# Attention phase: where the copies of the value sums and the broadcast reciprocals are staged between ScalarE and GpSimd, and how those staging buffers are recycled

A Trainium2 kernel in raw Bass, reviewed for correctness before it was run.

## The reference

~~~python
import jax, jax.numpy as jnp
from jax import lax
import numpy as np
D_MODEL = 1024
BATCH = 1
SEQ = 2048
DEPTH = 1
C_CONV = 512
CONV_WIDTH = 31
N_HEADS = 8
HEAD_DIM = 64
H_IDX = 8
D_IDX = 64
TOPK_MAX = 256
Q_BLOCK = 128
D_FF = 2816
N_BRANCH = 2
RMS_EPS = 1e-6
LN_EPS = 1e-5
IN_SIZES = (2 * C_CONV, N_HEADS * HEAD_DIM, HEAD_DIM, HEAD_DIM, H_IDX * D_IDX, D_IDX, H_IDX, N_BRANCH * D_MODEL)
N_IN = 2 * C_CONV + N_HEADS * HEAD_DIM + 2 * HEAD_DIM + H_IDX * D_IDX + D_IDX + H_IDX + N_BRANCH * D_MODEL
kernel_name = "hybrid_conformer_conv_dsa_gated_block"
def _rmsnorm(x, g):
    x32 = x.astype(jnp.float32)
    y = x32 * lax.rsqrt(jnp.mean(x32 * x32, axis=-1, keepdims=True) + RMS_EPS)
    return (y * g.astype(jnp.float32)).astype(x.dtype)
def _layernorm(x, g, b):
    x32 = x.astype(jnp.float32)
    mu = jnp.mean(x32, axis=-1, keepdims=True)
    xc = x32 - mu
    y = xc * lax.rsqrt(jnp.mean(xc * xc, axis=-1, keepdims=True) + LN_EPS)
    return (y * g.astype(jnp.float32) + b.astype(jnp.float32)).astype(x.dtype)
def _alibi_slopes(n):
    return jnp.exp2(-8.0 * jnp.arange(1, n + 1, dtype=jnp.float32) / n)
def _split_cols(u):
    parts, off = [], 0
    for sz in IN_SIZES:
        parts.append(u[..., off:off + sz])
        off += sz
    return parts
def _conv_module(u, conv_w, conv_b, ln_g, ln_b, w_pw_out):
    a, gt = u[..., :C_CONV], u[..., C_CONV:]
    h = a * jax.nn.sigmoid(gt)
    h = lax.conv_general_dilated(
        h, conv_w[:, None, :].astype(h.dtype), window_strides=(1,),
        padding=[(CONV_WIDTH - 1, 0)],
        dimension_numbers=('NWC', 'WIO', 'NWC'), feature_group_count=C_CONV) + conv_b
    h = jax.nn.silu(_layernorm(h, ln_g, ln_b))
    return h @ w_pw_out
def _dsa_attention(q, k, v, q_idx, k_idx, w_idx, slopes):
    B, L = q.shape[0], q.shape[1]
    topk = min(TOPK_MAX, L // 4)
    nb = L // Q_BLOCK
    def to_blocks(a):
        return jnp.moveaxis(a.reshape((B, nb, Q_BLOCK) + a.shape[2:]), 1, 0)
    s_pos = jnp.arange(L)
    gather = jax.vmap(lambda table, ii: table[ii])
    def block(xs):
        start, qb, qib, wb = xs
        t = start + jnp.arange(Q_BLOCK)
        causal = s_pos[None, :] <= t[:, None]
        rel = jax.nn.relu(jnp.einsum('bqhd,bsd->bqhs', qib, k_idx))
        score = jnp.einsum('bqh,bqhs->bqs', wb, rel).astype(jnp.float32)
        score = jnp.where(causal[None], score, -jnp.inf)
        _, idx = lax.top_k(score, topk)
        k_sel = gather(k, idx)
        v_sel = gather(v, idx)
        att = jnp.einsum('bqhd,bqkd->bhqk', qb, k_sel).astype(jnp.float32) * (HEAD_DIM ** -0.5)
        dist = (t[None, :, None] - idx).astype(jnp.float32)
        att = att - slopes[None, :, None, None] * dist[:, None]
        valid = (idx <= t[None, :, None])[:, None]
        att = jnp.where(valid, att, -jnp.inf)
        p = jax.nn.softmax(att, axis=-1).astype(v.dtype)
        return jnp.einsum('bhqk,bqkd->bqhd', p, v_sel)
    starts = jnp.arange(nb, dtype=jnp.int32) * Q_BLOCK
    out = lax.map(block, (starts, to_blocks(q), to_blocks(q_idx), to_blocks(w_idx)))
    return jnp.moveaxis(out, 0, 1).reshape(B, L, N_HEADS * HEAD_DIM)
def setup_inputs(seed: int = 0) -> dict:
    key = jax.random.key(seed)
    ks = jax.random.split(key, 20)
    f32 = jnp.float32
    def nrm(k, shape, fan_in):
        return jax.random.normal(k, shape, f32) * (fan_in ** -0.5)
    def gain(k, shape):
        return 1.0 + 0.02 * jax.random.normal(k, shape, f32)
    return {
        "x": jax.random.normal(ks[0], (BATCH, SEQ, D_MODEL), f32),
        "norm_mix": gain(ks[1], (DEPTH, D_MODEL)),
        "w_in": nrm(ks[2], (DEPTH, D_MODEL, N_IN), D_MODEL),
        "b_gate": 0.02 * jax.random.normal(ks[3], (DEPTH, N_BRANCH * D_MODEL), f32),
        "conv_w": nrm(ks[4], (DEPTH, CONV_WIDTH, C_CONV), CONV_WIDTH),
        "conv_b": 0.02 * jax.random.normal(ks[5], (DEPTH, C_CONV), f32),
        "conv_ln_g": gain(ks[6], (DEPTH, C_CONV)),
        "conv_ln_b": 0.02 * jax.random.normal(ks[7], (DEPTH, C_CONV), f32),
        "w_conv_out": nrm(ks[8], (DEPTH, C_CONV, D_MODEL), C_CONV),
        "w_attn_out": nrm(ks[9], (DEPTH, N_HEADS * HEAD_DIM, D_MODEL), N_HEADS * HEAD_DIM),
        "w_out": nrm(ks[10], (DEPTH, D_MODEL, D_MODEL), D_MODEL),
        "norm_ffn": gain(ks[11], (DEPTH, D_MODEL)),
        "w_ffn_gate": nrm(ks[12], (DEPTH, D_MODEL, D_FF), D_MODEL),
        "w_ffn_up": nrm(ks[13], (DEPTH, D_MODEL, D_FF), D_MODEL),
        "w_ffn_down": nrm(ks[14], (DEPTH, D_FF, D_MODEL), D_FF),
        "norm_final": gain(ks[15], (D_MODEL,)),
    }
def reference(x, norm_mix, w_in, b_gate, conv_w, conv_b, conv_ln_g, conv_ln_b,
              w_conv_out, w_attn_out, w_out, norm_ffn, w_ffn_gate, w_ffn_up,
              w_ffn_down, norm_final):
    B, L, _ = x.shape
    slopes = _alibi_slopes(N_HEADS)
    for layer in range(DEPTH):
        h = _rmsnorm(x, norm_mix[layer])
        u = h @ w_in[layer]
        u_conv, u_q, u_k, u_v, u_qi, u_ki, u_wi, u_g = _split_cols(u)
        y_conv = _conv_module(u_conv, conv_w[layer], conv_b[layer], conv_ln_g[layer],
                              conv_ln_b[layer], w_conv_out[layer])
        q = u_q.reshape(B, L, N_HEADS, HEAD_DIM)
        q_idx = u_qi.reshape(B, L, H_IDX, D_IDX) * (D_IDX ** -0.5)
        w_idx = u_wi * (H_IDX ** -0.5)
        y_attn = _dsa_attention(q, u_k, u_v, q_idx, u_ki, w_idx, slopes) @ w_attn_out[layer]
        g = jax.nn.sigmoid(u_g + b_gate[layer])
        merged = g[..., :D_MODEL] * y_conv + g[..., D_MODEL:] * y_attn
        x = x + merged @ w_out[layer]
        hf = _rmsnorm(x, norm_ffn[layer])
        x = x + (jax.nn.silu(hf @ w_ffn_gate[layer]) * (hf @ w_ffn_up[layer])) @ w_ffn_down[layer]
    return _rmsnorm(x, norm_final)
_drawn_inputs = setup_inputs
def setup_inputs(seed=0):
    import zlib
    import numpy as np
    out = dict(_drawn_inputs(seed))
    spreads = {}
    factors = {'b_gate': 8.0,
     'conv_b': 4.221,
     'conv_ln_g': 6.853,
     'conv_ln_b': 8.0,
     'norm_ffn': 4.074,
     'norm_final': 2.862}
    for name, (base, spread) in spreads.items():
        noise = np.random.default_rng([zlib.crc32(name.encode()), seed]).standard_normal(out[name].shape)
        drawn = base * np.exp(spread * noise) if base else spread * noise
        out[name] = __import__('jax').numpy.asarray(drawn.astype(out[name].dtype))
    for name, factor in factors.items():
        out[name] = (out[name] * factor).astype(out[name].dtype)
    return out
~~~

## The kernel before

This version failed with a data race:

~~~text
RaceCondition: Single-core race (core 0)
WRITE(TMP) without proper synchronization with prior op READ(PT) which is PE instruction #1031, but this WRITE is only synchronized with PE instructions through #1030.
Prior Instruction I-13892 :  PE Matmult wait:S[pt_ready]>=2 out=[dt.float32@PS_set+3584:[[4096, 128], [1, 256]]] in=[dt.float32r@PT_set+1024:[[2048, 128], [1, 256]], dt.float32r@VV_set:[[2048, 128], [1, 128]]] start_tensor_calc=True stop_tensor_calc=False tile_size=(128, 128) tile_position=(0, 0) 
Current Instruction I-3247 : ACT Activation wait:S[pv_psum]>=1 out=[dt.float32@TMP_set+1024:[[2048, 64], [1, 256]]] in=[dt.float32@PS_set+265216:[[4096, 64], [1, 256]], 0, 1, 0] func=ActivationFunctionType.Copy 
~~~

Parts that the change does not touch are left out, as marked.

~~~python
import concourse.bass as bass
from concourse import mybir
from concourse.bass import ds
from contextlib import ExitStack
def build_block(nc, A):
    f32, f32r = mybir.dt.float32, mybir.dt.float32r
    i32 = mybir.dt.int32
    ALU, ACT, AX = mybir.AluOpType, mybir.ActivationFunctionType, mybir.AxisListType
    P = 128
    SEQ, D = A["x"].shape[1], A["x"].shape[2]
    CC = A["conv_b"].shape[1]
    TAPS = A["conv_w"].shape[1]
    DFF = A["w_ffn_gate"].shape[2]
    HEADS, DH, TOPK = 8, 64, 256
    RMS_EPS, LN_EPS = 1e-6, 1e-5
    ROWS = 512
    GROUPS = SEQ // ROWS
    RT = ROWS // P
    KD = D // P
    KC = CC // P
    NF = DFF // P
    PARTS = [8, 8, 6]
    assert sum(PARTS) == NF
    LN_MEAN, LN_VAR = (5, 4, 4, 4), (6, 5, 5, 5)
    MASKED = -3.0e37
    BIG = 1.0e30
    COL_A, COL_GT = 0, CC
    COL_Q = 2 * CC
    COL_KV = COL_Q + HEADS * DH
    COL_QI = COL_KV + 2 * DH
    COL_KIWI = COL_QI + HEADS * DH
    COL_GA = COL_KIWI + DH + HEADS
    COL_GB = COL_GA + D
    N_CONV, N_Q, N_GATE, N_CO = 2 * KC, 2 * HEADS * DH // P, KD, KC
    A_CONV, A_Q = 0, N_CONV
    A_KV = A_Q + N_Q
    A_KIWI = A_KV + 1
    A_GB = A_KIWI + 1
    A_GA = A_GB + N_GATE
    A_CO = A_GA + N_GATE
    KEYS_FIRST = [A_KIWI, *range(A_Q + 4, A_Q + 8), *range(N_CONV), *range(A_Q, A_Q + 4), *range(A_KV, A_KV + 1),
                  *range(A_GB, A_CO + N_CO)]
    LEN = {"A": A_CO + N_CO, "C": HEADS * DH // P + KD, "F": 3 * NF}
    ORDER = [("A", 0), ("C", 0)]
# ... lines 45 to 47 left out
    BASE, TOTAL = {}, 0
# ... lines 49 to 52 left out
    PLACE = {"A": 0, "C": LEN["A"], "F": LEN["A"] + LEN["C"]}
    KEPT = sum(LEN.values())
    PHASE_OF = [ph for ph in ORDER for _ in range(LEN[ph[0]])]
    FRESH = [g == 0 for _, g in PHASE_OF]
    NTH_FRESH = [sum(FRESH[:c]) for c in range(TOTAL)]
    SLOT = [(c - BASE[PHASE_OF[c]]) % (2 if FRESH[c] else 3) for c in range(TOTAL)]
    LANDING = [sum(not FRESH[b] and SLOT[b] == SLOT[c] for b in range(c)) for c in range(TOTAL)]
# ... lines 60 to 106 left out
    IDX_UNITS = [sum(HEADS * len(units(b)) for b in blocks(g) if picks(b)) for g in range(GROUPS)]
    BITS = 31
    SPLIT = RT // 2
    COUNT_DVE, COUNT_ACT = SEQ - TOPK, SEQ
    PICKED = [sum(picks(b) for b in blocks(g)) for g in range(GROUPS)]
    x_v = A["x"][0].rearrange("(t p) d -> p t d", p=P)
    out_v = A["out"][0].rearrange("(t p) d -> p t d", p=P)
    win_v = A["w_in"][0].rearrange("(k p) n -> p k n", p=P)
    wco_v = A["w_conv_out"][0].rearrange("(k p) n -> p k n", p=P)
    wao_v = A["w_attn_out"][0].rearrange("(k p) n -> p k n", p=P)
    wout_v = A["w_out"][0].rearrange("(k p) n -> p k n", p=P)
    wg_v = A["w_ffn_gate"][0].rearrange("(k p) n -> p k n", p=P)
    wu_v = A["w_ffn_up"][0].rearrange("(k p) n -> p k n", p=P)
    wd_v = A["w_ffn_down"][0].rearrange("(k p) n -> p k n", p=P)
    gb_dram = nc.dram_tensor("gate_b_scratch", (GROUPS, P, KD, ROWS), f32, kind="Internal").ap()
    ma_dram = nc.dram_tensor("conv_branch_scratch", (GROUPS, P, KD, ROWS), f32, kind="Internal").ap()
    x1_dram = nc.dram_tensor("x1_scratch", (GROUPS, P, RT, D), f32, kind="Internal").ap()
    kept_dram = nc.dram_tensor("split_weights_scratch", (KEPT, P, 2, 1024), f32, kind="Internal").ap()
    qs_dram = nc.dram_tensor("q_scratch", (GROUPS, P, HEADS, ROWS), f32, kind="Internal").ap()
    ctx = ExitStack()
    with ctx:
        def sb(name, shape, dt):
            return ctx.enter_context(nc.sbuf_tensor(name, shape, dt))
        def region(first, second):
            with nc.sbuf_tensor(*first) as a:
                pass
            return a, sb(*second)
        def sem(name):
            return ctx.enter_context(nc.semaphore(name))
        attn, HT = region(("attn", [P, 2 * KD * ROWS], f32), ("HT", [P, 2, KD, ROWS], f32r))
        GAIN = attn[:, 6 * ROWS:8 * ROWS]
        NY = attn[:, KD * ROWS:2 * KD * ROWS].rearrange("p (t d) -> p t d", t=RT)
        att = attn[:, 0:4 * ROWS].rearrange("p (j n) -> p j n", j=4)
        rsb = attn[:, 4 * ROWS:4 * ROWS + 2 * P].rearrange("p (s n) -> p s n", s=2)
        probs, HF = region(("probs", [P, 4 * SEQ], f32), ("HF", [P, 2, KD, ROWS], f32r))
        XR, QS = region(("XR", [P, RT, D], f32), ("QS", [P, HEADS, ROWS], f32r))
        YS, QI = region(("YS", [P, RT, D], f32), ("QI", [P, HEADS, ROWS], f32r))
        DIAG = YS[:, 0, 0:2 * P].rearrange("p (t n) -> p t n", t=2)
        M = QI[:, :, :].rearrange("p (m a) n -> p m (a n)", m=2)
        ATS = QI[:, :, :].rearrange("p (m a) n -> p m a n", m=2)
        KH = sb("KH", [P, SEQ], f32r)
        KL = sb("KL", [P, SEQ], f32r)
        IH = sb("IH", [P, SEQ], f32r)
        IL = sb("IL", [P, SEQ], f32r)
        VV = sb("VV", [P, SEQ // P, 2, DH], f32r)
        WS = sb("WS", [P, 2, 2, 1024], f32r)
        RAW, W3 = region(("RAW", [P, 2, 1024], f32), ("W3", [P, 2, 1024], f32r))
        TMP, PT = region(("TMP", [P, 4, 512], f32), ("PT", [P, 2, 2, 512], f32r))
        W_SIZE = KC * (ROWS + TAPS - 1) + KC * ROWS + KD * ROWS
        W, WR = region(("W", [P, W_SIZE], f32), ("WR", [P, W_SIZE], f32r))
        XA = W[:, 0:RT * D].rearrange("p (t d) -> p t d", t=RT)
        VECTORS = (RT + 2) * D
        GW = ROWS + TAPS - 1
        GLU = W[:, 0:KC * GW].rearrange("p (c n) -> p c n", c=KC)
        ACC = W[:, KC * GW:KC * GW + KC * ROWS].rearrange("p (c n) -> p c n", c=KC)
        SWISH = [WR[:, at:at + KC * ROWS].rearrange("p (c n) -> p c n", c=KC) for at in (0, KC * GW)]
        SGA = W[:, KC * GW + KC * ROWS:].rearrange("p (c n) -> p c n", c=KD)
        XF = W[:, KC * GW + KC * ROWS:].rearrange("p (t d) -> p t d", t=RT)
        SC = W[:, 0:RT * SEQ].rearrange("p (t n) -> p t n", t=RT)
        SC0 = probs[:, 0:RT * 2 * ROWS].rearrange("p (t n) -> p t n", t=RT)[:, :, ROWS:2 * ROWS]
        GB = W[:, 0:KD * ROWS].rearrange("p (c n) -> p c n", c=KD)
        MA = W[:, KD * ROWS:2 * KD * ROWS].rearrange("p (c n) -> p c n", c=KD)
        pvb, pvl = TMP[:, 0:2, 0:3 * P], TMP[0:DH, 2:4, 0:2 * P]
        HIST = sb("HIST", [P, KC, TAPS - 1], f32)
        ident = sb("ident", [P, P], f32)
        meanm = sb("meanm", [P, P], f32)
        upper = sb("upper", [P, P], f32)
        flags, ties = region(("flags", [P, SEQ], mybir.dt.uint8), ("ties", [P, 2, 512], mybir.dt.float16))
        dist = sb("dist", [P, 512], mybir.dt.float16)
        vrow = W[0:44, VECTORS + CC:VECTORS + CC + P]
        vcol = sb("vcol", [P, 44], f32)
        cwrow = W[0:TAPS, VECTORS:VECTORS + CC]
        cw = sb("cw", [P, KC, 32], f32)
        wi = sb("wi", [P, RT, HEADS], f32)
        ssq = sb("ssq", [P, 4, 8], f32)
        m8 = sb("m8", [P, 8], f32)
        eps = sb("eps", [P, 1], f32)
        cand, flip = sb("cand", [P, RT], i32), sb("flip", [P, RT], i32)
        trial = sb("trial", [P, 32], i32)
        change, count, room = sb("change", [P, RT], i32), sb("count", [P, RT], f32), sb("room", [P, RT], f32)
        carry = sb("carry", [P, 1], f32)
        first_top = sb("first_top", [P, 2], f32)
        mx = sb("mx", [P, 4, 2], f32)
        den = sb("den", [P, 4, 2], f32)
        rs = sb("rs", [P, 2, 2], f32)
        PS = ctx.enter_context(nc.psum_tensor("PS", [P, 8, 512], f32))
        TAPSUM = PS[:, 4:8, :]
        V_MIX, V_FFN, V_BG, V_CB, V_LG, V_LB = 0, 8, 16, 32, 36, 40
        w_in_slot = [sem("w_arrived0"), sem("w_arrived1")]
        w_landed = [sem(f"split_landed{s}") for s in range(3)]
        w_kept = [sem("split_kept0"), sem("split_kept1")]
        w_hi, w_lo, w_used = sem("w_hi"), sem("w_lo"), sem("w_used")
        consts_in, consts_pool, vec_psum, vec_ready = sem("consts_in"), sem("consts_pool"), sem("vec_psum"), sem("vec_ready")
# ... lines 200 to 217 left out
        pt_psum, pt_hi, pt_ready, pt_used = sem("pt_psum"), sem("pt_hi"), sem("pt_ready"), sem("pt_used")
        rsb_ready, recip_done, pv_psum, bc_done, att_done = sem("rsb_ready"), sem("recip_done"), sem("pv_psum"), sem("bc_copied"), sem("att_done")
        at_hi, at_ready = sem("at_hi"), sem("at_ready")
        first_half_psum = sem("first_half_of_chunk_in_psum")
# ... lines 222 to 248 left out
        PAIRS = RT * HEADS // 2
# ... lines 250 to 256 left out
        PT_BASE = [sum(len(slots(a)[0]) for a in range(g)) for g in range(GROUPS)]
        def parts_of(g):
            return (g + 2) // 2
        PART_BASE = [sum(2 * PAIRS * parts_of(a) for a in range(g)) for g in range(GROUPS)]
# ... lines 261 to 270 left out
        EXP_BASE = [sum((4 if halved(a) else 2) * PAIRS for a in range(g)) for g in range(GROUPS)]
# ... lines 272 to 284 left out
        MASK_BASE = [sum((RT - 1) * (a + 1) for a in range(g)) for g in range(GROUPS + 1)]
# ... lines 286 to 289 left out
        def _(sp):
# ... lines 291 to 400 left out
            sp.wait_ge(y_out, 16 * RT * GROUPS)
        @block.gpsimd
        def _(pool):
            steps = [0]
# ... lines 405 to 408 left out
            def lo(c, slot):
                if not FRESH[c]:
                    return
                pool.wait_ge(w_hi, NTH_FRESH[c] + 1)
                nc.gpsimd.tensor_tensor(out=WS[:, slot, 1, :], in0=RAW[:, slot, :], in1=WS[:, slot, 0, :].bitcast(f32),
                                        op=ALU.subtract).then_inc(w_lo, 1)
            def lo_run(c0, n):
                for j in range(n):
                    lo(c0 + j, j % 2)
            chained(nc.gpsimd.memset(ident[:, :], 0.0))
            chained(nc.gpsimd.affine_select(out=ident[:, :], in_=ident[:, :], compare_op=ALU.not_equal, fill=1.0, base=0,
                                            pattern=[[-1, P]], channel_multiplier=1))
            nc.gpsimd.memset(meanm[:, :], 1.0 / CC)
            chained(nc.gpsimd.memset(upper[:, :], 0.0))
            nc.gpsimd.affine_select(out=upper[:, :], in_=upper[:, :], compare_op=ALU.is_ge, fill=MASKED, base=0,
                                    pattern=[[-1, P]], channel_multiplier=1).then_inc(consts_pool, 1)
            def distances(g):
                if g > 0:
                    pool.wait_ge(topk_done, g + 1)
                nc.gpsimd.iota(dist[:, :], pattern=[[1, 512]], base=0, channel_multiplier=-1,
                               allow_small_or_imprecise_dtypes=True).then_inc(dist_ready, 1)
            def finish_row(g, t, gain):
                if gain:
                    nc.gpsimd.tensor_tensor(out=NY[:, t, :], in0=NY[:, t, :], in1=GAIN, op=ALU.mult).then_inc(f_gained, 1)
                    return
                pool.wait_ge(f_rstd, g + 1)
                pool.wait_ge(gain_in, 16 * (g + 1))
                chained(nc.gpsimd.tensor_scalar(NY[:, t, :], NY[:, t, :], ssq[:, 1, 4 + t:5 + t], None, ALU.mult))
            def spread_sums(g, i):
                n = PAIRS * g + i
                pool.wait_ge(recip_done, n + 1)
                if n >= 2:
                    pool.wait_ge(pv_psum, n - 1)
                nc.gpsimd.tensor_copy(rsb[:, n % 2, :].rearrange("p (f d) -> p f d", f=2),
                                      rs[:, n % 2, :].rearrange("p (f o) -> p f o", o=1).to_broadcast([P, 2, DH])).then_inc(rsb_ready, 1)
            def weigh(g, i):
                n = PAIRS * g + i
                t, j = i // (HEADS // 2), i % (HEADS // 2)
                out = att[:, j, t * P:(t + 1) * P]
                pool.wait_ge(bc_done, n + 1)
                for e in range(2):
                    ins = nc.gpsimd.tensor_tensor(out=att[DH * e:DH * e + DH, j, t * P:(t + 1) * P],
                                                  in0=pvb[0:DH, n % 2, e * P:(e + 1) * P],
                                                  in1=pvl[:, n % 2, e * P:(e + 1) * P], op=ALU.add)
                chained(ins)
                nc.gpsimd.tensor_tensor(out=out, in0=out, in1=pvb[:, n % 2, 2 * P:3 * P], op=ALU.mult).then_inc(att_done, 2)
            def masks(g, t, first, last):
                for s, w in units(RT * g + t)[first:last]:
                    pool.wait_ge(marked, MASK_BASE[g] + (t - 1) * (g + 1) + s // 512 + 1)
                    sc = keys(g, t, s, w)
                    chained(nc.gpsimd.tensor_scalar(sc, sc, -BIG, float(s - (RT * g + t) * P), ALU.mult, ALU.add))
                    if t >= 2:
                        pool.wait_ge(s_masked, part(g, HEADS // 2 * (t - 1), 0, 0))
                    nc.gpsimd.tensor_tensor(out=M[:, t % 2, s:s + w], in0=sc, in1=dist[:, 0:w], op=ALU.add).then_inc(m_ready, 1)
            distances(0)
            h_done = 0
            y_done = 0
            for ph, g in ORDER:
                c0 = BASE[ph, g]
                if ph == "A":
                    lo_run(c0, LEN[ph])
                    continue
                if ph == "C":
                    pool.wait_ge(dist_ready, g + 1)
                    masks(g, 1, 0, RT)
                    for i in range(PAIRS + 1):
                        if i < PAIRS:
                            spread_sums(g, i)
                        if g == 0 and i == PAIRS - 1:
                            pool.wait_ge(pt_used, pt_end(g, PAIRS - 1) - 3)
                            lo(c0, 0)
                        if i > 0:
                            weigh(g, i - 1)
                        for t in (2, 3):
                            if i in (4 * t - 5, 4 * t - 4):
                                masks(g, t, *((0, 2) if i == 4 * t - 5 else (2, RT)))
# ... lines 485 to 492 left out
                for n in PARTS:
                    base_h = h_done
                    def product(j):
                        s = j % 2
                        pool.wait_ge(sg_done, base_h + j + 1)
                        pool.wait_ge(up_done, base_h + j + 1)
                        nc.gpsimd.tensor_tensor(out=TMP[:, s, :], in0=TMP[:, s, :], in1=TMP[:, 2 + s, :],
                                                op=ALU.mult).then_inc(h_prod, 1)
                    def h_lo(j):
                        pool.wait_ge(h_hi, base_h + j + 1)
                        nc.gpsimd.tensor_tensor(out=HT[:, 1, j, :], in0=TMP[:, j % 2, :], in1=HT[:, 0, j, :].bitcast(f32),
                                                op=ALU.subtract).then_inc(h_ready, 1)
                    def add_row(i):
                        t, half = RT - 1 - i // 2, i % 2
                        pool.wait_ge(y_copied, y_done // 2 + i // 2 + 1)
                        xr = XR[:, t, 512 * half:512 * half + 512]
                        nc.gpsimd.tensor_tensor(out=xr, in0=xr, in1=YS[:, t, 512 * half:512 * half + 512],
                                                op=ALU.add).then_inc(y_added, 1)
                    last_part = c0 + 3 * n == BASE[ph, g] + LEN["F"]
# ... lines 512 to 543 left out
                ms, y, t, hf = (ssq[:, i, 4:8] for i in range(4))
                chained(nc.gpsimd.tensor_scalar(ms, ssq[:, 3, 0:4], 1.0 / D, RMS_EPS, ALU.mult, ALU.add))
                chained(nc.gpsimd.memset(hf, -0.5))
                chained(nc.gpsimd.tensor_tensor(out=y, in0=ms, in1=hf, op=ALU.pow))
                chained(nc.gpsimd.tensor_tensor(out=t, in0=y, in1=y, op=ALU.mult))
                chained(nc.gpsimd.tensor_tensor(out=t, in0=t, in1=ms, op=ALU.mult))
                chained(nc.gpsimd.tensor_scalar(t, t, -0.5, 1.5, ALU.mult, ALU.add))
                nc.gpsimd.tensor_tensor(out=y, in0=y, in1=t, op=ALU.mult).then_inc(f_rstd, 1)
        @block.scalar
        def _(act):
            def hi(c, slot):
# ... lines 555 to 558 left out
                if n >= 2:
                    act.wait_ge(w_used, before(c, slot) + 1)
                    act.wait_ge(w_kept[slot], 16 * (n // 2))
                nc.scalar.activation(WS[:, slot, 0, :], RAW[:, slot, :], ACT.Copy).then_inc(w_hi, 1)
            def used(c):
                act.wait_ge(w_used, c + 1)
# ... lines 565 to 573 left out
            def square(n, src, t):
                if t >= 2:
                    act.wait_ge(ssq_done, RT * n + t - 1)
                nc.scalar.activation(TMP[:, 2 * (t % 2):2 * (t % 2) + 2, :].rearrange("p a n -> p (a n)"), src[:, t, :],
                                     ACT.Square, accum_out=ssq[:, 0, t:t + 1]).then_inc(ssq_done, 1)
            def squares(n, src):
# ... lines 580 to 584 left out
            def scale_third(first, src, dst):
                act.wait_ge(factors_ready, first + 1)
                nc.scalar.activation(dst[:, 2, :], src[:, 2, :], ACT.Copy, scale=ssq[:, 2, 2:3]).then_inc(third_scaled, 1)
            def roots(n, pair):
                act.wait_ge(ssq_done, RT * n + 2 * pair + 2)
                nc.scalar.activation(ssq[:, 2, 2 * pair:2 * pair + 2], ssq[:, 0, 2 * pair:2 * pair + 2], ACT.Sqrt, scale=1.0 / D,
                                     bias=eps[:, :]).then_inc(root_done, 1)
            def scale_rows(n, src, dst):
# ... lines 593 to 595 left out
                for t in range(RT):
                    nc.scalar.activation(dst[:, t, :], src[:, t, :], ACT.Copy, scale=ssq[:, 2, t:t + 1]).then_inc(xn_ready, 1)
            def transposed_hi(n, dst, vec, ks, bank0):
                for i, k in enumerate(ks):
                    act.wait_ge(xt_psum, KD * n + k + 1)
                    nc.scalar.activation(dst[:, 0, k, :], PS[:, bank0 + i, :], ACT.Copy,
                                         scale=vcol[:, vec + k:vec + k + 1]).then_inc(t_hi, 1)
            for ph, g in ORDER:
                c0 = BASE[ph, g]
                if ph == "A":
                    if g == 0:
# ... lines 607 to 612 left out
                        act.wait_ge(vec_psum, 1)
                        nc.scalar.activation(vcol[:, :], PS[:, 0, 0:44], ACT.Copy).then_inc(vec_ready, 1)
                        nc.scalar.activation(cw[:, :, 0:TAPS], PS[:, 1, 0:KC * 32].rearrange("p (c k) -> p c k", c=KC)[:, :, 0:TAPS],
                                             ACT.Copy).then_inc(vec_ready, 1)
                        scale_third(0, XA, XA)
                        act.wait_ge(vec_ready, 2)
# ... lines 619 to 624 left out
                    def q_copies(j):
# ... lines 626 to 632 left out
                        for e in range(2):
                            h = 2 * (j % 4) + e
                            scale = 2.0 ** (h + 1) * DH ** -0.5 if j < 4 else 1.0
                            nc.scalar.activation(dst[0:DH, h, :], PS[DH * e:DH * e + DH, q_bank(g, j), :], ACT.Copy,
                                                 scale=scale).then_inc(q_hi, 1)
                        hi(c + 2, c % 2)
                    def kv_copies(j):
# ... lines 640 to 643 left out
                        for e in range(2):
                            nc.scalar.activation(dst[DH * e:DH * e + DH, ROWS * g:ROWS * g + ROWS], PS[0:DH, bank, :],
                                                 ACT.Copy).then_inc(q_hi, 1)
                        nc.scalar.activation(TMP[:, 2 + j, :], PS[:, bank, :], ACT.Copy,
                                             scale=1.0 if j == 0 else HEADS ** -0.5).then_inc(kv_copied, 1)
                        hi(c + 2, c % 2)
                    def index_relus():
                        nonlocal idx_done
                        start = idx_done
                        for b in blocks(g):
                            if not picks(b):
                                continue
                            for h in range(HEADS):
                                for s, w in units(b):
                                    n = idx_done - start
                                    act.wait_ge(idx_psum, idx_done + 1)
                                    if idx_done >= 4:
                                        act.wait_ge(idx_sum, idx_done - 3)
                                    nc.scalar.activation(TMP[:, idx_done % 4, 0:w], PS[:, idx_bank(g, n), 0:w],
                                                         ACT.Relu, scale=DH ** -0.5).then_inc(idx_relu, 1)
                                    idx_done += 1
                                    if g == 1 and 3 * KD - 1 in woven_steps(g, n - 1):
# ... lines 666 to 675 left out
                    for c in range(KC):
# ... lines 677 to 680 left out
                        if KC * g + c >= 2:
                            act.wait_ge(glu_done, KC * g + c - 1)
                        nc.scalar.activation(TMP[:, c % 2, :], PS[:, conv_bank(g, 2 * c), :], ACT.Sigmoid).then_inc(sig_done, 1)
                        used(at + 1)
                        hi(at + 3, (at + 1) % 2)
# ... lines 686 to 693 left out
                    for d in range(KD):
# ... lines 695 to 698 left out
                        if n_before:
                            act.wait_ge(gb_out[s], 16 * n_before)
                        nc.scalar.activation(TMP[:, s, :], PS[:, (d + 2) % 4, :], ACT.Sigmoid,
                                             bias=vcol[:, V_BG + KD + d:V_BG + KD + d + 1]).then_inc(gb_stage, 1)
                        hi(c + 2, c % 2)
                        act.wait_ge(gb_stage, g * KD + d + 1)
                        act.dma_start(gb_dram[g, :, d, :], TMP[:, s, :]).then_inc(gb_out[s], 16)
                    act.wait_ge(kv_psum, g + 1)
                    nc.scalar.activation(VV[:, RT * g:RT * g + RT, 0, :],
                                         PS[:, 2, :].rearrange("p (t d) -> p t d", t=RT)[:, :, DH:2 * DH], ACT.Copy).then_inc(v_hi, 1)
                    for d in range(KD):
                        c = c0 + A_GA + d
# ... lines 711 to 714 left out
                        if d == LN_MEAN[g] - 1:
# ... lines 716 to 719 left out
                            for c in range(KC):
                                act.wait_ge(xc_ready, KC * g + c + 1)
                                nc.scalar.activation(TMP[:, c, :], ACC[:, c, :], ACT.Square).then_inc(sq_done, 1)
                        elif d == LN_VAR[g] - 1:
                            act.wait_ge(ln_sqrt, 2 * g + 1)
                            nc.scalar.activation(TMP[:, 1, :], TMP[:, 0, :], ACT.Sqrt).then_inc(ln_sqrt, 1)
                        elif d == KD - 2:
                            for c in range(KC):
                                act.wait_ge(ln_ready, KC * g + c + 1)
                                nc.scalar.activation(ACC[:, c, :], ACC[:, c, :], ACT.Silu, scale=vcol[:, V_LG + c:V_LG + c + 1],
                                                     bias=vcol[:, V_LB + c:V_LB + c + 1]).then_inc(sw_done, 1)
                                act.wait_ge(sw_done, KC * g + c + 1)
                                nc.scalar.activation(SWISH[0][:, c, :], ACC[:, c, :], ACT.Copy).then_inc(sw_hi, 1)
                    for q in range(N_CO):
                        c = c0 + A_CO + q
                        used(c)
                        hi(c + 2, c % 2)
                        for e in range(2):
                            d = 2 * q + e
                            act.wait_ge(ma_done, KD * g + d + 1)
                            act.dma_start(ma_dram[g, :, d, :], SGA[:, d, :]).then_inc(ma_out[d % 2], 16)
                    if g > 0:
                        act.wait_ge(q_free, 4 + (N_Q + 2) * (g + 1))
                        act.dma_start(qs_dram[g], QS[:, :, :].bitcast(f32)).then_inc(qs_out, 16)
                    if g > 0:
                        index_relus()
                elif ph == "C":
                    table, at = slots(g)
                    held, lag = ways(g)
                    U = g + 1
                    def bc_copy(k):
                        if k < 0 or k != at[table[k][0], 1].stop - 1:
                            return
                        i = table[k][0]
                        n = PAIRS * g + i
                        act.wait_ge(pv_psum, n + 1)
                        if n >= 2:
                            act.wait_ge(att_done, 2 * (n - 1))
                        nc.scalar.activation(pvl[:, n % 2, :], PS[DH:P, 6 + n % 2, 0:2 * P], ACT.Copy)
                        nc.scalar.activation(pvb[:, n % 2, :], PS[:, 6 + n % 2, 0:3 * P], ACT.Copy).then_inc(bc_done, 1)
                    def exponential(i, e, k0, k1):
                        row = prob(g, i, e)[:, k0 * P:k1 * P]
                        total = den[:, i % held + (held if k0 else 0), e:e + 1]
                        nc.scalar.activation(row, row, ACT.Exp, bias=mx[:, i % held, e:e + 1], scale=-1.0,
                                             accum_out=total).then_inc(exp_done, 1)
                    def second_half(i, e):
                        j = i if e else i - 1
                        if halved(g) and 0 <= j < PAIRS:
                            tiles = RT * g + j // (HEADS // 2) + 1
                            exponential(j, 1 - e, half_tiles(tiles), tiles)
                    for i in range(PAIRS + lag):
                        for e in range(2):
                            banks = at[i - lag, e] if i >= lag else range(0)
                            for u, k in enumerate(banks):
                                w = table[k][2] * 2 * P
                                act.wait_ge(pt_psum, PT_BASE[g] + k + 1)
                                if k >= 4:
                                    moved = place(k, len(table)) != k % 4
                                    act.wait_ge(pt_used, PT_BASE[g] + (len(table) - 3 if moved else k - 3))
                                nc.scalar.activation(pt_hl(g, k, len(table), 0, w), PS[:, 4 + k % 2, 0:w], ACT.Copy).then_inc(pt_hi, 1)
                                bc_copy(k - 3)
                                if u == 0:
                                    second_half(i, e)
                            if not banks:
                                second_half(i, e)
                            if i < PAIRS:
                                tiles = RT * g + i // (HEADS // 2) + 1
                                act.wait_ge(s_masked, part(g, i, e, parts_of(g) - 1) + 1)
                                if e == 0 and i >= held:
                                    act.wait_ge(recip_done, PAIRS * g + i - held + 1)
# ... lines 790 to 792 left out
                    for j in range(HEADS // 2):
                        if j == HEADS // 2 - 1:
                            bc_copy(len(table) - 1)
                        act.wait_ge(att_done, 2 * (PAIRS * (g + 1) - HEADS // 2 + j + 1))
                        nc.scalar.activation(ATS[:, 0, j, :], att_j(j), ACT.Copy).then_inc(at_hi, 1)
                    act.dma_start(XR[:, :, :], x_v[:, RT * g:RT * g + RT, :]).then_inc(xr_in, 16)
                    if g > 0:
                        act.wait_ge(y_out, 16 * RT * g)
                    for q in range(KC):
# ... lines 802 to 804 left out
                        for e in range(2):
                            d = 2 * q + e
                            act.wait_ge(mg_sum, KD * g + d + 1)
                            nc.scalar.activation(HT[:, 0, d, :], PS[:, d, :], ACT.Copy).then_inc(mg_hi, 1)
                    for q in range(KD):
                        c = c0 + KC + q
# ... lines 811 to 832 left out
                else:
# ... lines 834 to 849 left out
                    for p, n in enumerate(PARTS):
                        base_h = h_done
                        def h_hi_part(j):
                            act.wait_ge(h_prod, base_h + j + 1)
                            nc.scalar.activation(HT[:, 0, j, :], TMP[:, j % 2, :], ACT.Copy).then_inc(h_hi, 1)
                        last_part = c0 + 3 * n == BASE[ph, g] + LEN["F"]
                        for j in range(n):
# ... lines 857 to 860 left out
                            if j >= 2:
                                act.wait_ge(h_ready, base_h + j - 1)
                            nc.scalar.activation(TMP[:, s, :], PS[:, pair_bank(g, p, j), :], ACT.Silu).then_inc(sg_done, 1)
                            if j >= 1:
                                h_hi_part(j - 1)
# ... lines 866 to 868 left out
                            hi(c0 + 2 * j + 3, 1)
                            nc.scalar.activation(TMP[:, 2 + s, :], PS[:, pair_bank(g, p, j) + 1, :], ACT.Copy).then_inc(up_done, 1)
                            if j < n - 1:
                                count_rows()
# ... lines 873 to 883 left out
                        if not last_part:
                            if y_done:
                                act.wait_ge(y_added, 2 * y_done)
                            for i, t in enumerate(range(RT - 1, -1, -1)):
# ... lines 888 to 892 left out
                                nc.scalar.activation(YS[:, t, :], PS[:, 2 * t:2 * t + 2, :].rearrange("p a n -> p (a n)"),
                                                     ACT.Copy).then_inc(y_copied, 1)
                                y_done += 1
                        parts += 1
                        c0 += n
                    for t in range(RT):
                        act.wait_ge(ny_done, RT * g + t + 1)
                        if t:
                            act.wait_ge(f_ssq, RT * g + t)
                        nc.scalar.activation(TMP[:, 0:2, :].rearrange("p a n -> p (a n)"), NY[:, t, :], ACT.Square,
                                             accum_out=ssq[:, 3, t:t + 1]).then_inc(f_ssq, 1)
                    act.wait_ge(f_ssq, RT * (g + 1))
        @block.vector
        def _(dve):
# ... lines 907 to 949 left out
            MARKS = 4
# ... lines 951 to 1020 left out
            for ph, g in ORDER:
                c0 = BASE[ph, g]
                if ph == "A":
# ... lines 1024 to 1034 left out
                    def glu(c):
                        dve.wait_ge(w_used, c0 + place_in(g, 2 * c + 1) + 1)
                        dve.wait_ge(sig_done, KC * g + c + 1)
                        nc.vector.tensor_tensor(out=GLU[:, c, TAPS - 1:GW], in0=PS[:, conv_bank(g, 2 * c + 1), :], in1=TMP[:, c % 2, :],
                                                op=ALU.mult).then_inc(glu_done, 1)
                    def q_lo(j):
                        dst = QS if j < 4 else QI
                        for e in range(2):
                            h = 2 * (j % 4) + e
                            scale = 2.0 ** (h + 1) * DH ** -0.5 if j < 4 else 1.0
                            dve.wait_ge(q_hi, q_hi_at(g, j, e))
                            ins = nc.vector.scalar_tensor_tensor(out=dst[DH:2 * DH, h, :], in0=PS[DH * e:DH * e + DH, q_bank(g, j), :],
                                                                 scalar=scale, in1=dst[0:DH, h, :].bitcast(f32), op0=ALU.mult,
                                                                 op1=ALU.subtract)
                        ins.then_inc(q_free, 1)
                    def kv_lo(j):
# ... lines 1051 to 1053 left out
                        for e in range(2):
                            cols = slice(ROWS * g, ROWS * g + ROWS)
                            ins = nc.vector.tensor_tensor(out=lo_t[DH * e:DH * e + DH, cols], in0=PS[0:DH, 0 if g == 0 else j, :],
                                                          in1=hi_t[0:DH, cols].bitcast(f32), op=ALU.subtract)
                        ins.then_inc(q_free, 1)
# ... lines 1059 to 1109 left out
                    TURNS = 3 if split_counts(g) else len(chosen) + 2
# ... lines 1111 to 1170 left out
                    if g == 0:
# ... lines 1172 to 1174 left out
                        dve.wait_ge(wi_psum, 1)
                        nc.vector.tensor_copy(wi[:, :, :], PS[:, 1, :].rearrange("p (t d) -> p t d", t=RT)[:, :, DH:DH + HEADS]).then_inc(wi_copied, 1)
                        dve.wait_ge(wi_copied, 1)
                        index_rows()
# ... lines 1179 to 1226 left out
                    dve.wait_ge(var_psum, g + 1)
                    nc.vector.tensor_scalar(TMP[:, 0, :], PS[:, 3, :], LN_EPS, None, ALU.add).then_inc(ln_sqrt, 1)
                    dve.wait_ge(ln_sqrt, 2 * g + 2)
                    ms, y, t = TMP[:, 0, :], TMP[:, 1, :], TMP[:, 2, :]
# ... lines 1231 to 1267 left out
                elif ph == "C":
                    table, at = slots(g)
                    held, lag = ways(g)
                    U = g + 1
# ... lines 1272 to 1374 left out
        def _(pe):
# ... lines 1376 to 1468 left out
            for ph, g in ORDER:
# ... lines 1470 to 1592 left out
                elif ph == "C":
# ... lines 1594 to 1597 left out
                    U = g + 1
# ... lines 1599 to 1610 left out
                    def values(k):
# ... lines 1612 to 1615 left out
                        if k0 == 0 and n >= 2:
                            pe.wait_ge(bc_done, n - 1)
                        pe.wait_ge(pt_ready, PT_BASE[g] + k + 1)
                        o = PS[:, 6 + n % 2, 0:2 * P]
# ... lines 1620 to 1694 left out
_INS = ["x", "norm_mix", "w_in", "b_gate", "conv_w", "conv_b", "conv_ln_g", "conv_ln_b", "w_conv_out", "w_attn_out",
        "w_out", "norm_ffn", "w_ffn_gate", "w_ffn_up", "w_ffn_down", "norm_final"]
def kernel(**inputs):
# ... lines 1698 to 1702 left out
    for name in _INS:
        a = np.ascontiguousarray(inputs[name])
        arrays[f"in_{name}"] = a
        aps[name] = nc.dram_tensor(f"in_{name}", a.shape, mybir.dt.from_np(a.dtype), kind="ExternalInput").ap()
    aps["out"] = nc.dram_tensor("out_0", arrays["in_x"].shape, mybir.dt.float32, kind="ExternalOutput").ap()
# ... lines 1708 to 1711 left out
~~~

## The change

The copies of the value product (`pvb`, `pvl`) lay in `TMP`, which shares its memory with the transposed probabilities `PT`, so ScalarE could overwrite columns that TensorE was still reading. The change moves both buffers into the attention region, right behind `rsb`, where the phase has free columns. There is room for one copy only, so the two-way rotation goes. ScalarE now waits until GpSimd has finished the previous pair before it copies the next one.

~~~diff
--- before.py
+++ after.py
@@ -137,8 +137,10 @@
         GAIN = attn[:, 6 * ROWS:8 * ROWS]
         NY = attn[:, KD * ROWS:2 * KD * ROWS].rearrange("p (t d) -> p t d", t=RT)
         att = attn[:, 0:4 * ROWS].rearrange("p (j n) -> p j n", j=4)
         rsb = attn[:, 4 * ROWS:4 * ROWS + 2 * P].rearrange("p (s n) -> p s n", s=2)
+        pvb = attn[:, 4 * ROWS + 2 * P:4 * ROWS + 5 * P]
+        pvl = attn[0:DH, 4 * ROWS + 5 * P:4 * ROWS + 7 * P]
         probs, HF = region(("probs", [P, 4 * SEQ], f32), ("HF", [P, 2, KD, ROWS], f32r))
         XR, QS = region(("XR", [P, RT, D], f32), ("QS", [P, HEADS, ROWS], f32r))
         YS, QI = region(("YS", [P, RT, D], f32), ("QI", [P, HEADS, ROWS], f32r))
         DIAG = YS[:, 0, 0:2 * P].rearrange("p (t n) -> p t n", t=2)
@@ -165,9 +167,8 @@
         SC = W[:, 0:RT * SEQ].rearrange("p (t n) -> p t n", t=RT)
         SC0 = probs[:, 0:RT * 2 * ROWS].rearrange("p (t n) -> p t n", t=RT)[:, :, ROWS:2 * ROWS]
         GB = W[:, 0:KD * ROWS].rearrange("p (c n) -> p c n", c=KD)
         MA = W[:, KD * ROWS:2 * KD * ROWS].rearrange("p (c n) -> p c n", c=KD)
-        pvb, pvl = TMP[:, 0:2, 0:3 * P], TMP[0:DH, 2:4, 0:2 * P]
         HIST = sb("HIST", [P, KC, TAPS - 1], f32)
         ident = sb("ident", [P, P], f32)
         meanm = sb("meanm", [P, P], f32)
         upper = sb("upper", [P, P], f32)
@@ -447,12 +448,12 @@
                 out = att[:, j, t * P:(t + 1) * P]
                 pool.wait_ge(bc_done, n + 1)
                 for e in range(2):
                     ins = nc.gpsimd.tensor_tensor(out=att[DH * e:DH * e + DH, j, t * P:(t + 1) * P],
-                                                  in0=pvb[0:DH, n % 2, e * P:(e + 1) * P],
-                                                  in1=pvl[:, n % 2, e * P:(e + 1) * P], op=ALU.add)
+                                                  in0=pvb[0:DH, e * P:(e + 1) * P],
+                                                  in1=pvl[:, e * P:(e + 1) * P], op=ALU.add)
                 chained(ins)
-                nc.gpsimd.tensor_tensor(out=out, in0=out, in1=pvb[:, n % 2, 2 * P:3 * P], op=ALU.mult).then_inc(att_done, 2)
+                nc.gpsimd.tensor_tensor(out=out, in0=out, in1=pvb[:, 2 * P:3 * P], op=ALU.mult).then_inc(att_done, 2)
             def masks(g, t, first, last):
                 for s, w in units(RT * g + t)[first:last]:
                     pool.wait_ge(marked, MASK_BASE[g] + (t - 1) * (g + 1) + s // 512 + 1)
                     sc = keys(g, t, s, w)
@@ -752,12 +753,12 @@
                             return
                         i = table[k][0]
                         n = PAIRS * g + i
                         act.wait_ge(pv_psum, n + 1)
-                        if n >= 2:
-                            act.wait_ge(att_done, 2 * (n - 1))
-                        nc.scalar.activation(pvl[:, n % 2, :], PS[DH:P, 6 + n % 2, 0:2 * P], ACT.Copy)
-                        nc.scalar.activation(pvb[:, n % 2, :], PS[:, 6 + n % 2, 0:3 * P], ACT.Copy).then_inc(bc_done, 1)
+                        if n >= 1:
+                            act.wait_ge(att_done, 2 * n)
+                        nc.scalar.activation(pvl, PS[DH:P, 6 + n % 2, 0:2 * P], ACT.Copy)
+                        nc.scalar.activation(pvb, PS[:, 6 + n % 2, 0:3 * P], ACT.Copy).then_inc(bc_done, 1)
                     def exponential(i, e, k0, k1):
                         row = prob(g, i, e)[:, k0 * P:k1 * P]
                         total = den[:, i % held + (held if k0 else 0), e:e + 1]
                         nc.scalar.activation(row, row, ACT.Exp, bias=mx[:, i % held, e:e + 1], scale=-1.0,
~~~

## The check

The check is the build for the chip, then a run in the instruction-level simulator with its race detector on. The run must end, and the outputs must be finite and agree with the reference within bounds. The ways it can end:

A. it passes
B. a data race: two accesses to the same memory (SBUF, PSUM or DRAM) that nothing orders, a PSUM bank conflict among them
C. a semaphore race: a wait that different increments can meet, or an increment or clear that is not ordered with a wait and can change what the wait sees
D. deadlock or hang: instructions wait on each other for ever, whether the build finds the cycle, the simulator stops, or the run times out
E. NaN or inf turns up in an output or on the way
F. wrong values: finite, but they differ from the reference by more than the check allows
G. a read of memory that was never written or still holds another tile's data, or an access out of bounds
H. the build refuses the kernel: no space, an operand or instruction that the hardware rules do not allow, or a check of the builder such as low-precision accumulation
I. the chip stops the program with an error

## The review, before the run

**New addresses (most at risk).** `attn` has 2·8·512 = 8192 columns.
- `att` takes 0–2047 and `rsb` takes 2048–2303.
- `pvb` takes 2304–2687 and `pvl` takes 2688–2943, on partitions 0–63.
- `GAIN` starts at 3072 and `NY` at 4096.

No visible view overlaps another. The reported conflict, `TMP[0:64, 2, 0:256]` against `PT[:, 1, 0, :]`, is gone because neither buffer lies in `TMP` any more.

**Aliasing with `HT`.** The new columns are `HT[:, 0, 4, :]` and `HT[:, 0, 5, :]`.
- Earlier TensorE reads of `HT`, in the projections or the FFN, precede the pair's value matmuls on the same queue. ScalarE waits `act.wait_ge(pv_psum, n + 1)` before it writes.
- `h_lo` on GpSimd reads `HT` and increments `h_ready`, which by its role gates the down projection on TensorE. The order should therefore reach ScalarE through TensorE.
- Later, ScalarE writes `HT[:, 0, d, :]` only after the `ATS` loop. At j = 3 that loop waits `att_done` for 2·PAIRS·(g+1), so every `weigh` has finished reading.

**One buffer, ScalarE to GpSimd.**
- Write before read: `bc_done` is attached to the second copy. The `pvl` copy precedes it on the same in-order engine. The kernel relies on such prefixes elsewhere, for example `meanm` under `consts_pool`.
- Read before overwrite: `weigh` adds 2 to `att_done` once per pair, on its last instruction. Copy n waits for `2 * n`, which means weighs 0 to n−1 are complete. For n = 1 it waits for 2, and for n = 16 (first pair of group 1) it waits for 32. The counts are exact.

**Deadlock from the tighter wait.** Copy n needs weigh n−1, and on GpSimd, within a group, that follows `spread_sums(g, i)` for pair n.
- Copy n already needed `pv_psum` n+1. Columns 2P:3P of that bank hold the broadcast reciprocals, so `rsb` of pair n must already have been written.
- `spread_sums` n has therefore passed, and weigh n−1 then needs only `bc_done` n, from the previous copy. The masks come after `weigh` in each trip and cannot stand between.
- The one extra item is `lo(c0, 0)` at g = 0, i = 15. It sits before weigh 14, which copy 15 now needs (30). Copy 15 is issued at j = 3, and the j = 2 trip already waits for `att_done` 2·(16−4+3) = 30. No new edge appears.

**PSUM banks.** Banks 6 and 7 still alternate with `n % 2`. TensorE waits `bc_done, n - 1` before it restarts a bank, which covers copy n−2. This is unchanged.

**Shapes and partitions.**
- `pvb` is [128, 384] against `0:3 * P`, and `pvl` is [64, 256] against `0:2 * P`.
- The adds read two inputs that both start at partition 0 and write partitions 64e to 64e+63. These are the operand forms the earlier version already built with.
- The visible uses of both names have lost the `n % 2` index.

**Values.** Output partitions 0–63 and 64–127 hold the products with the high and low halves of V. They are summed per head, then multiplied by the reciprocal laid out as (head, d). Every byte of `pvb` and `pvl` that is read has been written by the two copies.

**Least trusted place.** `pt_hl`, `place` and `prob` are not shown. If one of the four transposed-probability places lay in `HT` between columns 2304 and 2943, the race would come back at a new address. The halving from two buffers to one fits a layout limited to the eight blocks of P columns below 6·ROWS, of which seven are used. That suggests the free space was counted. A second doubt is that the earlier run stopped at its first pair, so the later part of the attention phase is unproven in that version.

Chances: A 75, B 9, C 1, D 4, E 1, F 6, G 1, H 2, I 1.

Forecast: A

## The result

The version failed with a data race.

~~~text
RaceCondition: Serialization hazard (Pool instruction with Q7 core 4 writing SBUF partitions 64-79 then Pool instruction with Q7 core 0 writing SBUF partitions 64-79): the earlier instruction is Pool instruction #53 and engine Pool is only synchronized with Pool instructions through #52 when the current instruction issues; two Q7 cores both reading, or both writing, the same 16 SBUF partitions at the same time can corrupt data and hang the Pool engine (seen on trn2 hardware). Make the Pool engine wait for the earlier instruction's completion before it issues the current one.
Earlier instruction:
I-1320 :  PL TensorCopy wait:S[recip_done]>=2 out=[dt.float32@attn_set+2176:[[8192, 128], [1, 128]]] in=[dt.float32@rs_set+2:[[4, 128], [1, 2], [0, 64]]]  update:S[rsb_ready]++1
Current instruction:
I-1323 :  PL TensorTensor out=[dt.float32@attn_set+524288:[[8192, 64], [1, 128]]] in=[dt.float32@attn_set+2432:[[8192, 64], [1, 128]], dt.float32@attn_set+2816:[[8192, 64], [1, 128]]] op=AluOpType.add  update:S[pool_step]++1
~~~

## The repair

A later version passed the same check. Against the failing version:

~~~diff
--- before.py
+++ after.py
@@ -440,24 +440,24 @@
                 pool.wait_ge(recip_done, n + 1)
                 if n >= 2:
                     pool.wait_ge(pv_psum, n - 1)
                 nc.gpsimd.tensor_copy(rsb[:, n % 2, :].rearrange("p (f d) -> p f d", f=2),
                                       rs[:, n % 2, :].rearrange("p (f o) -> p f o", o=1).to_broadcast([P, 2, DH])).then_inc(rsb_ready, 1)
             def weigh(g, i):
                 n = PAIRS * g + i
                 t, j = i // (HEADS // 2), i % (HEADS // 2)
                 out = att[:, j, t * P:(t + 1) * P]
+                pool.wait_ge(rsb_ready, min(n + 2, PAIRS * (g + 1)))
                 pool.wait_ge(bc_done, n + 1)
                 for e in range(2):
-                    ins = nc.gpsimd.tensor_tensor(out=att[DH * e:DH * e + DH, j, t * P:(t + 1) * P],
+                    chained(nc.gpsimd.tensor_tensor(out=att[DH * e:DH * e + DH, j, t * P:(t + 1) * P],
                                                   in0=pvb[0:DH, e * P:(e + 1) * P],
-                                                  in1=pvl[:, e * P:(e + 1) * P], op=ALU.add)
-                chained(ins)
+                                                  in1=pvl[:, e * P:(e + 1) * P], op=ALU.add))
                 nc.gpsimd.tensor_tensor(out=out, in0=out, in1=pvb[:, 2 * P:3 * P], op=ALU.mult).then_inc(att_done, 2)
             def masks(g, t, first, last):
                 for s, w in units(RT * g + t)[first:last]:
                     pool.wait_ge(marked, MASK_BASE[g] + (t - 1) * (g + 1) + s // 512 + 1)
                     sc = keys(g, t, s, w)
                     chained(nc.gpsimd.tensor_scalar(sc, sc, -BIG, float(s - (RT * g + t) * P), ALU.mult, ALU.add))
                     if t >= 2:
                         pool.wait_ge(s_masked, part(g, HEADS // 2 * (t - 1), 0, 0))
                     nc.gpsimd.tensor_tensor(out=M[:, t % 2, s:s + w], in0=sc, in1=dist[:, 0:w], op=ALU.add).then_inc(m_ready, 1)
@@ -469,23 +469,23 @@
                 if ph == "A":
                     lo_run(c0, LEN[ph])
                     continue
                 if ph == "C":
                     pool.wait_ge(dist_ready, g + 1)
                     masks(g, 1, 0, RT)
                     for i in range(PAIRS + 1):
                         if i < PAIRS:
                             spread_sums(g, i)
+                        if i > 0:
+                            weigh(g, i - 1)
                         if g == 0 and i == PAIRS - 1:
                             pool.wait_ge(pt_used, pt_end(g, PAIRS - 1) - 3)
                             lo(c0, 0)
-                        if i > 0:
-                            weigh(g, i - 1)
                         for t in (2, 3):
                             if i in (4 * t - 5, 4 * t - 4):
                                 masks(g, t, *((0, 2) if i == 4 * t - 5 else (2, RT)))
                         if g > 0 and 5 <= i < 5 + 2 * RT:
                             finish_row(g - 1, (i - 5) // 2, (i - 5) % 2)
                     if g == 0:
                         pool.wait_ge(pt_used, pt_end(g, PAIRS - 1))
                         pool.wait_ge(at_ready, HEADS // 2)
                         lo(c0 + 1, 1)
~~~

## Which parts matter

Each of these was run through the same check:

- only the part of the repair at lines 449 to 454 (from `pool.wait_ge(bc_done, n + 1)`) of the failing version: passed the check
- only the part of the repair at lines 478 to 478 (from `if g == 0 and i == PAIRS - 1:`) of the failing version: failed with a data race, as before
- only the part of the repair at lines 481 to 482 (from `if i > 0:`) of the failing version: deadlocked ("DeadlockException: Deadlock detected! / simulate(): machine quiescent with 8 timeline(s) still parked — deadlock: /   core 0 I-1336: parked on SemWait { wait: SyncWait { sync_type: semaphore, id: 189, ant_name: Some("recip_done"), wait_mode: sem_ge_imm, wait_value: Some(6), wait_reg: None }, receive_overhead_ns: 8 }")

## Why

**The two instructions.** `attn` rows have 8192 columns.
- The earlier instruction writes at `attn_set+2176` and waits `S[recip_done]>=2`. `rsb` starts at column 2048 and 2176 is its slot 1, so this is `spread_sums` for n = 1. It covers 128 partitions, with Q7 core 4 writing 64-79.
- The current instruction writes at `attn_set+524288`, and 524288 / 8192 is partition 64, column 0. Its inputs are columns 2432 (2304 + 128, `pvb`) and 2816 (2688 + 128, `pvl`) from partition 0. This is the e = 1 add of `weigh(0, 0)`.

The e = 1 add reads partitions 0-63 and writes 64-127. The message says that core 0, not core 4, writes its partitions 64-79.

**The missing order.** In trip i = 1 the code runs `spread_sums(g, i)` and then `weigh(g, i - 1)`. The only wait between them is `pool.wait_ge(bc_done, n + 1)` with value 1. That leads back through ScalarE's copy for pair 0 and can show only that pair 0's sums were spread. It does not reach the copy for n = 1, which just went into the queue. This fits "only synchronized with Pool instructions through #52" against #53. The e = 0 add between them is not waited for, because `chained(ins)` stands after the loop.

The bytes do not overlap: columns 2176–2303 against 0–127. The hazard is two Q7 cores writing the same 16 partitions at once. The Trainium skill's GPSIMD page says that consecutive Pool instructions are no barrier between cores.

**What the change did.** It moved `pvb` and `pvl` and tightened `att_done`. Neither the partitions of the e = 1 add nor the order of `spread_sums` and `weigh` changed. The earlier version stopped at ScalarE's `pvl` copy for pair 0, ahead of the `bc_done` that `weigh(0, 0)` needs. The hazard was therefore already in the text and not yet reached. That the old version would have raised it with its first race removed is not run.

**The repair.** The part at lines 449 to 454 alone passed. It adds two things.
- `pool.wait_ge(rsb_ready, min(n + 2, PAIRS * (g + 1)))` makes Pool wait for the spread copy just issued. For n = 0 that is 2, the completion of the very instruction the message names.
- `chained(...)` now wraps each add, so Pool waits for the e = 0 add before it issues the e = 1 add.

This is a cure: it supplies the completion wait that the message asks for.

**What each half does.** They were not run apart. In the passing part, `lo(c0, 0)` still stands between `spread_sums` and `weigh(0, 14)`, and no `rsb_ready` count covers it. Chaining the e = 0 add is the visible step that could. Chaining alone may therefore be enough, but that is not run, and the body of `chained` is left out.

**The move of the `weigh` call.** The first part passed without it, so the check does not need it.
- Inserting the early call alone, at line 478, kept the race: the call still follows `spread_sums` with no wait for that copy.
- Removing the late call alone, at 481 to 482, leaves no `weigh` in the loop. In code order ScalarE's copy for pair 1 waits `att_done` 2, which only the last line of `weigh` is seen to raise. On Pool, `spread_sums` for n = 5 waits `recip_done` 6, the parked wait printed. The links between them on the other engines are left out. This deadlock belongs to half of a move and says nothing about the race.

## On a chip

By the tool's message, yes: two Q7 cores writing the same 16 partitions at once can corrupt data and hang the Pool engine, and it says this was seen on trn2 hardware. The Trainium skill's GPSIMD page supports the missing order, since a core starts the next Pool instruction as soon as its own share of the last is done. How often this pair of instructions would really overlap is not shown.

## The review in hindsight

The step that stopped short, though true as stated, is "The adds read two inputs that both start at partition 0 and write partitions 64e to 64e+63. These are the operand forms the earlier version already built with." The shift from partitions 0–63 to 64–127 was seen, but only as a question of legality. Whether Pool's eight cores stay in step from one instruction to the next was not checked.

The printed code showed the missing order; that disjoint columns do not excuse it is the rule in the tool's message. `spread_sums(g, i)` writes 128 partitions, `weigh(g, i - 1)` follows in the same trip, and in trip 1 the only wait in between is `bc_done, n + 1`, which nothing shown ties to the newer spread copy. The review even stated that order in its deadlock paragraph, for progress only. Its ordering checks covered pairs of different engines and, on ScalarE and TensorE, in-order issue. It did not check one Pool instruction against the next for a memory hazard.

It also leaned on the earlier version having built with these forms. It did note that the earlier run stopped at its first pair, which means `weigh` had not run in that version's check. B got 9, and the place named as least trusted, a possible overlap with the hidden `pt_hl` places, was not the cause.

## What to carry to other kernels

On GpSimd, look for any instruction whose output starts at a different partition than the output of another Pool instruction that writes some of the same partitions. Where that has one core writing another core's partitions, as here, find the completion wait or explicit drain that orders it after every earlier Pool instruction in which a different core writes those partitions, and the one that holds later such Pool instructions until it is done, even where the columns are disjoint. A semaphore that comes back through other engines says nothing of Pool instructions later than the newest one it depends on, so count which one that is. When a change removes a first failure, review the code behind that point as new, since the failed run may not have reached it.
